# A change to a kernel

A Trainium2 kernel in Tile. Each change is traced through the code before it is run; then its result is given, and at the end why.

## The inputs

From the reference program:

~~~python
D_MODEL = 1024
BATCH = 1
SEQ = 1024
DEPTH = 1
CHUNK = 64
Q_BLOCK = 128
A_HEADS = 8
A_HEAD_DIM = 64
A_WIDTH = A_HEADS * A_HEAD_DIM
IDX_HEADS = 4
IDX_DIM = 64
TOPK_MAX = 256
REL_BUCKETS = 32
REL_MAX_DIST = 128
SSM_GROUPS = 16
SSM_GROUP_CH = 16
SSM_WIDTH = SSM_GROUPS * SSM_GROUP_CH
SSM_STATE = 64
DT_MIN = 0.001
DT_MAX = 0.1
MEM_TOKENS = 256
MEM_HEADS = 4
MEM_HEAD_DIM = 64
MEM_WIDTH = MEM_HEADS * MEM_HEAD_DIM
N_BRANCHES = 3
FFN_DIM = 2816
NORM_EPS = 1e-6
IN_SPLITS = (A_WIDTH, A_HEAD_DIM, A_HEAD_DIM, IDX_HEADS * IDX_DIM, IDX_DIM, IDX_HEADS,
             SSM_WIDTH, MEM_WIDTH, N_BRANCHES * D_MODEL)
W_IN_COLS = (A_WIDTH + 2 * A_HEAD_DIM + IDX_HEADS * IDX_DIM + IDX_DIM + IDX_HEADS
             + SSM_WIDTH + MEM_WIDTH + N_BRANCHES * D_MODEL)
kernel_name = 'hybrid_dsa_s5_memory_macaron_block'
~~~

The reference program's inputs, by name, type and shape:

~~~text
x: float32 [1, 1024, 1024]
mem: float32 [1, 256, 1024]
ffn1_norm: float32 [1, 1024]
ffn1_w_in: float32 [1, 1024, 5632]
ffn1_w_out: float32 [1, 2816, 1024]
mix_norm: float32 [1, 1024]
w_in: float32 [1, 1024, 4548]
a_q_gain: float32 [1, 64]
a_k_gain: float32 [1, 64]
rel_bias: float32 [32, 8]
w_o_a: float32 [1, 512, 1024]
ssm_lambda_re: float32 [1, 16, 64]
ssm_lambda_im: float32 [1, 16, 64]
ssm_log_dt: float32 [1, 16]
ssm_b_re: float32 [1, 16, 64, 16]
ssm_b_im: float32 [1, 16, 64, 16]
ssm_c_re: float32 [1, 16, 16, 64]
ssm_c_im: float32 [1, 16, 16, 64]
ssm_d: float32 [1, 256]
w_glu: float32 [1, 256, 2048]
mem_norm: float32 [1, 1024]
w_mem_kv: float32 [1, 1024, 512]
m_q_gain: float32 [1, 64]
m_k_gain: float32 [1, 64]
w_o_m: float32 [1, 256, 1024]
w_out: float32 [1, 1024, 1024]
ffn2_norm: float32 [1, 1024]
ffn2_w_in: float32 [1, 1024, 5632]
ffn2_w_out: float32 [1, 2816, 1024]
final_norm: float32 [1, 1024]
~~~

## The kernel

This version passes the check below. Parts that the changes do not touch are left out, as marked.

~~~python
from contextlib import ExitStack, contextmanager
import concourse.bass as bass
import concourse.tile as tile
from concourse import mybir
from concourse._compat import with_exitstack
F32 = mybir.dt.float32
F16 = mybir.dt.float16
BF = mybir.dt.bfloat16
I32 = mybir.dt.int32
AF = mybir.ActivationFunctionType
OP = mybir.AluOpType
AX = mybir.AxisListType
PSUM = bass.MemoryType.PSUM
DRAM = bass.MemoryType.DRAM
P = 128
S = 1024
D = 1024
ND = D // P
HT = 512
FFN = 2816
NF = FFN // P
EPS = 1e-6
SCALE_C, INV_C = float(204 << 23), float(254 << 23)
# ... lines 24 to 34 left out
ATT_ORDER = (0, 1, 2, 3, 4, 5, 6, 7)
# ... lines 36 to 54 left out
class Model:
# ... lines 56 to 60 left out
        self.dma, self.end = 0.0, 0.0
        self.wrote, self.used, self.last, self.slots, self.ring, self.free = {}, {}, {}, {}, {}, set()
        for n in self.ENGINES:
            setattr(self, n, Engine(self, n, getattr(nc, n)))
    def tile(self, t, bufs):
        ring = self.slots.setdefault(t.tensor.slot_key(), [])
        ring.append(t.tensor.name)
        if len(ring) > bufs:
            self.ring[t.tensor.name] = self.last.get(ring[-bufs - 1], 0.0)
        return t
# ... lines 71 to 92 left out
    def count(self, e, op, aps, acc):
        out, ins = aps[0], [a for a in aps[1:] if a is not acc]
        outs = [out] if acc is None else [out, acc]
        at = max([self.t[e]] + [self.ring.get(a.tensor.name, 0.0) for a in outs])
# ... lines 97 to 102 left out
        if op == "dma_start":
            self.t[e] = at + 0.06
            self.dma = max(self.dma, at) + 128 * max(out.free_size(), ins[0].free_size()) * 4 / 320e3
            end, e = self.dma + 2.2, "dma"
        else:
            end = self.t[e] = at + self.cost(e, op, out, ins) + (0.093 if acc is not None and e == "scalar" else 0.0)
# ... lines 109 to 123 left out
        self.threads, self.ev, self.fired, self.stream = [], {}, [], None
# ... lines 125 to 127 left out
    def add(self, gen, prio):
        self.threads.append([prio, self.t, None, gen])
# ... lines 130 to 140 left out
        m.end = self.t
# ... lines 142 to 171 left out
class Seg:
    def __init__(self, parts, nk, cols, rows=None, mul=1.0, base=None, k0=0):
        self.parts, self.nk, self.cols, self.rows, self.mul, self.base, self.k0 = parts, nk, cols, rows, mul, base, k0
        self.n = nk * cols
    def ready(self, t):
        return self.rows is None or self.rows.n >= self.k0 + self.nk and t >= self.rows.at[self.k0 + self.nk - 1]
    def cuts(self):
        n, m = (self.n, S) if self.rows is None else (self.nk, max(1, S // 2 // self.cols))
        return [(c, min(n, c + m)) for c in range(0, n, m)]
    def of_rows(self, a):
        return a[:, self.k0:self.k0 + self.nk]
class WBlock:
    def __init__(self, kb, segs, uses):
        self.kb, self.segs, self.uses = kb, segs, uses
        self.n = sum(g.n for g in segs)
        self.stage, self.at = 0, 0.0
# ... lines 188 to 199 left out
        self.f = nc.tile(kb.wst.tile([P, self.n], F32, name="wf", tag="wf"), 2)
# ... lines 201 to 225 left out
    def scale(self, g):
# ... lines 227 to 233 left out
        g.s, g.inv = t[:, 1:2], t[:, 2:3]
# ... lines 235 to 241 left out
        self.inv = self.segs[0].inv
    def split(self, g, c0, c1):
# ... lines 244 to 247 left out
        hl = self.parts[:, 2 * g.o:2 * g.o + 2 * n]
        h, l = hl[:, 0:n], hl[:, n:2 * n]
        g.hl = hl.rearrange("p (j k c) -> p j k c", j=2, k=g.nk)
# ... lines 251 to 258 left out
        self.hl = self.segs[0].hl
# ... lines 260 to 262 left out
    def go(self, mark=None):
# ... lines 264 to 269 left out
        end, m.end = m.end, 0.0
        f(*a)
        self.stage += 1
        self.at, m.end = m.end, max(end, m.end if f == self.split else 0.0)
class Stream:
# ... lines 275 to 277 left out
    def add(self, blocks):
        for b in blocks:
            self.pos[id(b)] = len(self.blocks)
            self.blocks.append(b)
    def begin(self, w, segs=None):
        i = self.pos[id(w)]
        if i > self.seen + 1:
            yield f"block{i - 1}"
        if i > self.seen:
            assert i == self.seen + 1
            self.seen = i
            self.sched.ev[f"block{i}"] = self.sched.t
        w.go(None if segs is None else ("split", segs - 1))
    @staticmethod
    def end(w):
        w.uses -= 1
# ... lines 294 to 305 left out
class Rows:
    def __init__(self, kb, nk, tag, pool=None):
        self.kb, self.nk, self.tag, self.pool, self.t = kb, nk, tag, pool, {}
        self.inv = kb.const.tile([P, nk], F32, name=tag + "i")
        self.inv2 = kb.const.tile([P, nk], F32, name=tag + "j")
        self.n, self.at, self.late = 0, {}, []
    def put(self, k, src, unit=None):
        self.late += [self.steps(k, src, unit)]
        self.more()
# ... lines 315 to 319 left out
    def steps(self, k, src, unit):
        kb, nc = self.kb, self.kb.nc
        t = kb.small.tile([P, 3], F32, name="rsc", tag="rsc", bufs=4)
        hl = self.t[k] = self.pool.tile([P, 2, S], F16, name=self.tag, tag=f"{self.tag}{k}")
# ... lines 324 to 326 left out
        inv = self.inv[:, k:k + 1]
# ... lines 328 to 335 left out
        self.n, self.at[k] = k + 1, nc.t["vector"] + 0.12
    def x(self, half):
        return lambda i, k: self.t[k][:, i, half * HT:(half + 1) * HT]
class Builder:
    def __init__(self, ctx, tc):
        self.ctx, self.tc, self.nc = ctx, tc, Model(tc.nc)
        en = ctx.enter_context
        self.const = en(tc.tile_pool(name="const", bufs=1))
        self.small = en(tc.tile_pool(name="small", bufs=2))
        self.wst = en(tc.tile_pool(name="wst", bufs=2))
        self.whl = en(tc.tile_pool(name="whl", bufs=3))
        self.tmp = en(tc.tile_pool(name="tmp", bufs=2))
        self.ps = None
        self.dram = en(tc.tile_pool(name="dram", bufs=1, space=DRAM))
        self.sched = Sched(self.nc)
        self.stream = self.sched.stream = Stream(self.sched)
# ... lines 352 to 367 left out
    def psum(self, name, mm, ms, lg=0, ao=0):
        with self.tc.tile_pool(name=name, bufs=1, space=PSUM) as self.ps:
# ... lines 370 to 374 left out
    def mm(self):
        return self.bank("mm")
    def ms(self):
        return self.bank("ms")
    def t2(self, name):
        return self.nc.tile(self.tmp.tile([P, HT], F32, name=name, tag="t2", bufs=4), 4)
    def pow2(self, t, a, s):
        nc = self.nc
        nc.vector.tensor_scalar(a.bitcast(I32), t.bitcast(I32), 24, 23, op0=OP.logical_shift_right,
                                op1=OP.logical_shift_left)
# ... lines 385 to 389 left out
        nc.vector.tensor_scalar(y.bitcast(I32), v.bitcast(I32), 1, None, op0=OP.logical_shift_right)
# ... lines 391 to 468 left out
    def load_x(self, pool, xa, xd, xt, gains):
# ... lines 470 to 489 left out
        def scale(t):
# ... lines 491 to 547 left out
    def norm_split(self, xa, half, ss, gi, name):
# ... lines 549 to 555 left out
        for k in range(ND + 1):
# ... lines 557 to 560 left out
            if k:
                o = hv[:, k - 1, :, half * HT:(half + 1) * HT]
                nc.scalar.activation(o[:, 0], hs[k - 1], AF.Copy)
                nc.vector.tensor_tensor(o[:, 1], hs.pop(k - 1), o[:, 0], op=OP.subtract)
# ... lines 565 to 567 left out
    def square_add(self, ss, x, first):
# ... lines 569 to 571 left out
        else:
            sq = self.t2("sq")
            nc.scalar.activation(sp(sq), x, AF.Square)
            nc.vector.tensor_tensor(ss, ss, sq, op=OP.add)
    def matmul3(self, out, w, x, nk, swap=False, ks=None):
        nc = self.nc
        for k in range(nk) if ks is None else ks:
            for i, (a, b) in enumerate(((0, 0), (1, 0), (0, 1)) if swap else ((0, 0), (0, 1), (1, 0))):
                nc.tensor.matmul(out, w(a, k), x(b, k), start=k == 0 and i == 0, stop=k == nk - 1 and i == 2)
# ... lines 581 to 588 left out
    def ffn_blocks(self, w_in, w_out, gi, rows):
        a = [WBlock(self, [Seg([(0, w_in[:, f * P:(f + 1) * P]), (P, w_in[:, FFN + f * P:FFN + (f + 1) * P])], ND, 2 * P,
                               base=self.ginv[:, gi:gi + 1])], 2) for f in range(NF)]
        return a, [self.out_block(w_out[:, d * P:(d + 1) * P], rows, 2) for d in range(ND)]
    def out_block(self, w, rows, uses):
        n = rows.nk - 2
        cuts = ((0, n), (n, 2))
        return WBlock(self, [Seg([(0, w[k0 * P:(k0 + nk) * P])], nk, w.shape[1], rows, mul=0.5, k0=k0)
                             for k0, nk in cuts], uses)
    def ffn_in(self, name, pool, a, rows, xa, before=None):
        nc = self.nc
        hv = self.hview(xa)
        gt = {}
        for i, (f, half) in enumerate(self.head_order(NF)):
# ... lines 603 to 605 left out
            yield from self.stream.begin(w)
            g, u = self.mm(), self.mm()
            for j, out in ((0, g), (1, u)):
                for k0 in range(0, ND, 4):
                    self.matmul3(out, lambda i, k: w.hl[:, i, k, j * P:(j + 1) * P],
                                 lambda i, k: hv[:, k, i, half * HT:(half + 1) * HT], ND, ks=range(k0, k0 + 4))
                    if j * 4 + k0 < 8:
                        yield None
            self.stream.end(w)
# ... lines 615 to 617 left out
            if half == 0:
                gt[f] = pool.tile([P, 2, HT], F32, name="gt", tag="gt", bufs=2)
            si = self.t2("si")
            nc.scalar.activation(si, g, AF.Silu, scale=w.inv)
            nc.vector.scalar_tensor_tensor(gt[f][:, half], u, w.inv, si, op0=OP.mult, op1=OP.mult)
            if half == 1:
                rows.put(f, gt[f].rearrange("p h t -> p (h t)"))
                rows.flush()
            yield None
    def out_stage(self, blocks, rows, new_xo, xd_in, per, m, done):
# ... lines 628 to 632 left out
        order = self.tail_order(ND, m)
        x_in(*order[0])
        for i, (d, half) in enumerate(order):
            w = blocks[d // per]
            c = (d % per) * P
            yield from self.stream.begin(w, 1)
            acc, end = self.mm(), self.bank("lg")
            x, t = rows.x(half), xo.pop((d, half))
            g = w.segs[0]
            cuts = [0, g.nk // 3, 2 * g.nk // 3, g.nk] if g.nk > 8 else [0, g.nk]
            for k0, k1 in zip(cuts, cuts[1:]):
                self.matmul3(acc, lambda i, k: g.hl[:, i, k, c:c + P], x, g.nk, ks=range(k0, k1))
                yield None
            nc.vector.scalar_tensor_tensor(t, acc, g.inv, t, op0=OP.mult, op1=OP.add)
            yield from self.stream.begin(w)
            g1 = w.segs[1]
            self.matmul3(end, lambda i, k: g1.hl[:, i, k, c:c + P], lambda i, k: x(i, g1.k0 + k), g1.nk)
            self.stream.end(w)
            if i + 1 < len(order):
                x_in(*order[i + 1])
            yield from done(d, half, end, g1, t)
    def keep_x(self, name, xa, ss, xd_out):
        nc = self.nc
        def done(d, half, acc, w, xo):
            nc.vector.scalar_tensor_tensor(xa[:, d, :, half], sp(acc), w.inv, sp(xo), op0=OP.mult, op1=OP.add)
            nc.sync.dma_start(sp(xd_out[d, half]), xa[:, d, :, half])
            self.square_add(ss[half], xa[:, d, :, half], d == 0)
# ... lines 660 to 663 left out
    def bias_strip(self, rel_bias, pool):
# ... lines 665 to 669 left out
        io = pool.tile([P, P], I32, name="rio")
        nc.gpsimd.iota(io, pattern=[[1, P]], base=1 - P, channel_multiplier=1)
# ... lines 672 to 681 left out
        br = self.dram.tile([8, 384], F32, name="brow")
# ... lines 683 to 687 left out
        self.strip = self.dram.tile([P, 8, 256], F32, name="strip")
        for h in range(0, 8, 2):
            pt = self.ms()
            nc.tensor.matmul(pt, flip, up[:, h:h + 2].rearrange("p h n -> p (h n)"), start=True, stop=True)
            o = self.t2("ro")
            nc.scalar.activation(o, pt, AF.Copy, scale=self.ca[:, 0:1])
# ... lines 694 to 701 left out
    def key_parts(self, pool, k, n, out, scale=None):
        nc = self.nc
        kh = pool.tile([P, n, 2, 2, 64], F16, name="kh", tag="kh")
        for j in range(2):
            if scale is None:
                nc.scalar.activation(kh[:, :, 0, j], k, AF.Copy)
                nc.vector.tensor_tensor(kh[:, :, 1, j], k, kh[:, :, 0, j], op=OP.subtract)
            else:
                nc.scalar.activation(kh[:, :, 0, j], k, AF.Copy, scale=scale)
                nc.vector.scalar_tensor_tensor(kh[:, :, 1, j], k, scale, kh[:, :, 0, j], op0=OP.mult, op1=OP.subtract)
        yield "dep"
        for j in range(2):
# ... lines 714 to 720 left out
            nc.scalar.activation(o, src, AF.Copy)
            yield None
    def mem_kv(self, pool, mem, w):
        nc = self.nc
        t = pool.tile([P, 2, D], F32, name="mt")
# ... lines 726 to 739 left out
        for k in range(0, ND, 2):
# ... lines 741 to 745 left out
            for j in range(2):
                nc.scalar.activation(mT[:, k + j], pt[:, j * 256:(j + 1) * 256], AF.Copy,
                                     scale=self.gcol[:, 4, k + j:k + j + 1])
# ... lines 749 to 754 left out
        self.mk = self.dram.tile([P, 2, 4, 2, P], F16, name="mk")
        self.mv = self.dram.tile([P, 2, 2, 256], F16, name="mv")
        for j in range(2):
            for i in range(2):
# ... lines 759 to 762 left out
                nc.scalar.activation(o, pt[:, 0:256], AF.Copy)
# ... lines 764 to 773 left out
        nc.scalar.activation(self.junk(HT), mv.rearrange("p i c -> p (i c)"), AF.Square, accum_out=sv)
        yield "dep"
        self.cross_pow2(sv, 1, self.mvs)
        nc.vector.tensor_scalar(self.mvs[:, 2:3], self.mvs[:, 0:1], INV_MUL, None, op0=OP.mult)
        mvp = kt.rearrange("p i h d -> p (i h d)").bitcast(F16).rearrange("p (j i c) -> p j i c", j=2, i=2)
        nc.scalar.activation(mvp[:, 0], mv, AF.Copy, scale=self.mvs[:, 1:2])
        nc.vector.scalar_tensor_tensor(mvp[:, 1], mv, self.mvs[:, 1:2], mvp[:, 0], op0=OP.mult, op1=OP.subtract)
# ... lines 781 to 798 left out
    def s5_params(self, pool):
        nc = self.nc
        NQ, L, C = 8, 8, 16
        dr = lambda n, sh: self.dram.tile(sh, F32, name="s5" + n)
# ... lines 803 to 847 left out
        nc.scalar.activation(cth, th, AF.Sin, scale=0.5)
# ... lines 849 to 890 left out
        for q in range(0, NQ, 2):
# ... lines 892 to 895 left out
            o = self.t2("bo")
            nc.scalar.activation(o, pt, AF.Copy)
# ... lines 898 to 981 left out
    def query_turn(self, xh, out):
        nc = self.nc
        for i0 in range(0, xh.shape[1], 8):
# ... lines 985 to 987 left out
            nc.scalar.activation(out(i0), pt.rearrange("p (t h n) -> p t h n", t=2, h=4), AF.Copy)
            yield None
    def tok_unit(self, w, n, tok):
        yield from self.stream.begin(w)
        o = self.mm()
        for k0 in range(0, ND, 4):
            self.matmul3(o[:, 0:n], tok, lambda i, k: w.hl[:, i, k, 0:n], ND, swap=True, ks=range(k0, k0 + 4))
            if k0 == 0:
                yield None
        self.stream.end(w)
        return o
    def feat_unit(self, w, c0, hv, half):
        yield from self.stream.begin(w)
        o = self.mm()
        for k0 in range(0, ND, 4):
            self.matmul3(o, lambda i, k: w.hl[:, i, k, c0:c0 + P], lambda i, k: hv[:, k, i, half * HT:(half + 1) * HT], ND,
# ... lines 1004 to 1006 left out
        self.stream.end(w)
        return o
    def idx_main(self, w, hv):
        nc = self.nc
        for half in range(2):
# ... lines 1012 to 1014 left out
            for i in range(4):
# ... lines 1016 to 1020 left out
                nc.vector.tensor_scalar(self.wi[:, 1, t], ss[:, 1:2].to_broadcast([P, 4]), INV_MUL / 16, w.inv,
# ... lines 1022 to 1024 left out
                nc.scalar.activation(x[:, :, 0], ov, AF.Copy, scale=ss[:, 2:3])
                nc.vector.scalar_tensor_tensor(x[:, :, 1], ov, ss[:, 2:3], x[:, :, 0], op0=OP.mult, op1=OP.subtract)
                nc.scalar.activation(self.kf[:, t], o[:, 256:320], AF.Copy)
                nc.scalar.activation(self.junk(64), o[:, 256:320], AF.Square, accum_out=self.kss[:, t:t + 1])
                nc.scalar.activation(self.wi[:, 0, t], o[:, 320:324], AF.Copy, scale=w.inv)
# ... lines 1030 to 1034 left out
    def idx_side(self, pool, w):
# ... lines 1036 to 1046 left out
        nc.vector.tensor_scalar(sc[:, 2:3], sc[:, 0:1], INV_MUL, w.inv, op0=OP.mult, op1=OP.mult)
        nc.vector.scalar_tensor_tensor(self.wi[:, 0], self.wi[:, 0], sc[:, 2:3], self.wi[:, 1], op0=OP.mult, op1=OP.mult)
        yield "dep"
        yield from self.key_parts(pool, self.kf, 8, lambda p: kT[:, p], scale=sc[:, 1:2])
        yield "dep"
        for b in TOPK_ORDER:
            W = P * (b + 1)
            wk = self.wk[b]
            for c0 in range(0, W, HT):
                c1 = min(W, c0 + HT)
                n = c1 - c0
                for h in range(4):
# ... lines 1059 to 1061 left out
                    r = self.t2("sr")
# ... lines 1063 to 1084 left out
    def topk_act(self):
# ... lines 1086 to 1088 left out
        tile_ = lambda nm, dt=F32: self.mx.tile([P, n], dt, name="ka" + nm)
        thr, low, d, u, acc, wc = tile_("thr", I32), tile_("low", I32), tile_("d", I32), tile_("u"), tile_("acc"), tile_("wc")
# ... lines 1091 to 1095 left out
        for k in [None] + list(range(30, -1, -1)):
            for i, b in enumerate(blocks):
                if k is None:
                    yield f"score{b}"
                nc.scalar.activation(self.junk(P * (b + 1)), self.wk[b], AF.Sign, bias=tf[:, i:i + 1], scale=-1.0,
# ... lines 1101 to 1130 left out
    def topk_dve(self):
        nc = self.nc
        thr, cnt, u, d = {}, {}, {}, {}
        for b in TOPK_DVE:
            thr[b], d[b] = (self.mx.tile([P, 1], I32, name=f"k{x}{b}") for x in "td")
            cnt[b], u[b] = (self.mx.tile([P, 1], F32, name=f"k{x}{b}") for x in "cu")
# ... lines 1137 to 1176 left out
    def s5_main(self, w, hv):
        nc = self.nc
        h5 = hv.rearrange("p k j (n s) -> p k j s n", s=8)
        for j in range(8):
            o = yield from self.tok_unit(w, 256, lambda i, k: h5[:, k, i, j])
            nc.scalar.activation(self.us[:, :, 7 - j], o[:, 0:256].rearrange("p (g c) -> p g c", c=16), AF.Copy,
                                 scale=w.inv)
# ... lines 1184 to 1186 left out
    def s5_side(self, pool, rows):
# ... lines 1188 to 1195 left out
        for e in range(2):
            for f in range(2):
                e4 = 2 * e + f
                us = self.us[:, 4 * e4:4 * e4 + 4]
                if e4 < 3:
                    fetch(e4 + 1)
                t = tabs.pop(e4)
# ... lines 1203 to 1207 left out
                for g in range(4):
                    nc.tensor.transpose(pt[:, g * P:(g + 1) * P], us[:, g].rearrange("p j c -> p (j c)"), self.ident)
                nc.scalar.activation(ut.rearrange("p g n -> p (g n)"), pt, AF.Copy)
# ... lines 1211 to 1249 left out
                nc.scalar.activation(g1, g1, AF.Tanh, scale=GELU_B)
                ys = us.rearrange("p g j c -> p (g j c)").rearrange("p (i g c) -> p g i c", i=8, g=4)
# ... lines 1252 to 1254 left out
                nc.scalar.activation(ys, v4(g1), AF.Copy)
# ... lines 1256 to 1258 left out
            for i0 in range(0, 8, 4):
                pt = self.ms()
                for i in range(4):
                    for f in range(2):
                        ys = self.us[:, 8 * e + 4 * f:8 * e + 4 * f + 4].rearrange("p g j c -> p (g j c)")
                        nc.tensor.matmul(pt[64 * f:64 * f + 64, i * P:(i + 1) * P], ys[:, (i0 + i) * 64:(i0 + i + 1) * 64],
                                         self.ident, start=True, stop=True)
                nc.scalar.activation(yv[:, i0:i0 + 4], pt.rearrange("p (s n) -> p s n", s=4), AF.Copy)
                yield None
            rows.put(e, yt)
# ... lines 1269 to 1271 left out
    def heads_main(self, w, hv, nh, name, v=None):
        nc = self.nc
        for half in range(2):
# ... lines 1275 to 1280 left out
            for i in range(4):
                t = 4 * half + i
                o = yield from self.tok_unit(w, P if v is not None else 256, lambda j, k: hv[:, k, j, t * P:(t + 1) * P])
                nc.scalar.activation(x[:, i * nh:(i + 1) * nh].rearrange("p h d -> p (h d)"), o[:, 0:nh * 64],
                                     AF.Copy, scale=w.inv)
                if v is not None:
                    nc.scalar.activation(v[:, t], o[:, 64:P], AF.Copy, scale=w.inv)
# ... lines 1288 to 1291 left out
    def heads_side(self, kT, v, outs):
        nc = self.nc
        for half in range(2):
            yield f"kv.{half}"
            x = self.hx.pop(("kv", half))
# ... lines 1297 to 1299 left out
            yield from self.key_parts(self.hp, x, 4, lambda p: kT[:, p, half * HT:(half + 1) * HT])
        self.cross_pow2(self.vss, 8, self.vs)
        nc.vector.tensor_scalar(self.vs[:, 2:3], self.vs[:, 0:1], INV_MUL, None, op0=OP.mult)
        t = self.t2("vp").bitcast(F16)
        tv = t.rearrange("p (t j d) -> p t j d", t=8, j=2)
        nc.scalar.activation(tv[:, :, 0], v, AF.Copy, scale=self.vs[:, 1:2])
        nc.vector.scalar_tensor_tensor(tv[:, :, 1], v, self.vs[:, 1:2], tv[:, :, 0], op0=OP.mult, op1=OP.subtract)
# ... lines 1307 to 1309 left out
        for name, out in outs:
            for half in range(2):
                yield f"{name}.{half}"
                x = self.hx.pop((name, half))
# ... lines 1314 to 1316 left out
                nc.scalar.activation(xh[:, :, 0], x, AF.Copy)
# ... lines 1318 to 1323 left out
    def prob_turn(self, pT, p, cols):
        nc = self.nc
        for k0 in range(0, len(cols), 4):
# ... lines 1327 to 1332 left out
            nc.scalar.activation(hi, pt, AF.Copy, scale=P_SCALE)
            nc.vector.scalar_tensor_tensor(lo, pt, P_SCALE, hi, op0=OP.mult, op1=OP.subtract)
    def out_parts(self, oh, o, z):
# ... lines 1336 to 1339 left out
        on = self.t2("on")[:, 0:nh * 64].rearrange("p (h d) -> p h d", h=nh)
        nc.vector.tensor_tensor(on, o.rearrange("p (h d) -> p h d", h=nh), z[:, :, None].to_broadcast([P, nh, 64]),
                                op=OP.mult)
        nc.scalar.activation(oh[:, 0], on, AF.Copy)
        nc.vector.tensor_tensor(oh[:, 1], on, oh[:, 0], op=OP.subtract)
    def out_turn(self, oh, dst):
# ... lines 1346 to 1352 left out
        nc.scalar.activation(dst.rearrange("p a n -> p (a n)"), pt[:, 0:n * P], AF.Copy)
    def mem_attention(self, pool, qT):
# ... lines 1355 to 1360 left out
        def logits(t):
            sm = self.small.tile([P, 2, 4], F32, name="msm", tag="msm", bufs=6)
            pe = nc.tile(pool.tile([P, 4, 256], F32, name="mp", tag="mp", bufs=3), 3)
            for j in range(2):
# ... lines 1365 to 1370 left out
                for r in range(2):
                    h = 2 * j + r
                    nc.vector.tensor_scalar(pe[:, h], lg[:, r * 256:(r + 1) * 256], 1.0, UNDER, op0=OP.mult, op1=OP.max,
                                            accum_out=sm[:, 0, h:h + 1])
            nc.vector.tensor_scalar(sm[:, 0], sm[:, 0], self.cm[:, 2:3], None, op0=OP.mult)
            st[t] = pe, sm
        def exps(t):
            pe, sm = st[t]
            for h in range(4):
                nc.scalar.activation(pe[:, h], pe[:, h], AF.Exp, bias=sm[:, 0, h:h + 1], scale=self.cm[:, 1:2],
                                     accum_out=sm[:, 1, h:h + 1])
        def turn(t):
            pe, sm = st[t]
            pT = pool.tile([P, 2, 8, P], F16, name="mpT", tag="mpT", bufs=2)
            self.prob_turn(pT, pe.rearrange("p h n -> p (h n)"), range(0, S, P))
            st[t] = pT, sm
        def mix(t):
            pT, sm = st[t]
# ... lines 1389 to 1393 left out
            self.out_parts(oh, o, sm[:, 1])
        def out(t):
            self.out_turn(st.pop(t), qT[:, t])
        yield from self.in_turn(S // P, logits, exps, turn, mix, out)
        self.sched.fire("om")
        yield None
    def attention(self, strip, xf, qT, kT, v):
        nc = self.nc
        part = lambda i, n=S: xf[:, i * HT:i * HT + n]
# ... lines 1403 to 1408 left out
        units = [(b, range(h, h + n)) for b in ATT_ORDER for n in (8 // (b + 1) if b != 2 else 2,) for h in range(0, 8, n)]
        def logits(i):
            b, heads = units[i]
# ... lines 1412 to 1414 left out
            if heads[0] == 0:
                zs[b] = self.small.tile([P, 8], F32, name="zs", tag="zs", bufs=4)
            lg = {}
            for j, h in enumerate(heads):
                sm = self.small.tile([P, 4], F32, name="asm", tag="asm", bufs=20)
                e0 = j * W if b != 2 else j * HT
# ... lines 1421 to 1425 left out
                for e, k0, m in pieces:
                    if e // HT not in lg:
                        lg[e // HT] = self.bank("lg")
                    o = lg[e // HT][:, e % HT:e % HT + m]
# ... lines 1430 to 1435 left out
                for c, (e, k0, m) in enumerate(pieces):
                    src, dst, mx = lg[e // HT][:, e % HT:e % HT + m], pe[:, e:e + m], sm[:, c:c + 1]
                    if c == 0:
                        nc.vector.tensor_tensor_reduce(dst, src, strip[:, h, 256 - m:256], 1.0, UNDER, op0=OP.add,
                                                       op1=OP.max, accum_out=mx)
                    else:
                        nc.vector.tensor_scalar(dst, src, 1.0, UNDER, op0=OP.mult, op1=OP.max, accum_out=mx)
                if c == 0:
                    nc.vector.tensor_scalar(sm[:, 3:4], sm[:, 0:1], self.ca[:, 2:3], None, op0=OP.mult)
                else:
                    if c == 2:
                        nc.vector.tensor_tensor(sm[:, 0:1], sm[:, 0:1], sm[:, 1:2], op=OP.max)
                    nc.vector.tensor_scalar(sm[:, 3:4], sm[:, 0:1], sm[:, c:c + 1], self.ca[:, 2:3], op0=OP.max, op1=OP.mult)
                todo.append((pe[:, e0:e0 + W], sm[:, 3:4], zs[b][:, h:h + 1]))
            st[i] = pe
        def exps(i):
            while todo:
                a, m, z = todo.pop(0)
                nc.scalar.activation(a, a, AF.Exp, bias=m, scale=self.ca[:, 1:2], accum_out=z)
        def turn(i):
            b, heads = units[i]
            pe, W = st.pop(i), P * (b + 1)
# ... lines 1458 to 1460 left out
            for j in range(len(heads)):
                e0 = j * W if b != 2 else j * HT
                cols += [e0 + (n - P * (b + 1 - k) if k > b - 2 else 256 + k * P) for k in range(b + 1)]
            self.prob_turn(pT, pe, cols)
        def mix(i):
            b, heads = units[i]
            pT = st.pop((i, "T"))
            if heads[0] == 0:
                st["o"] = self.bank("ao")
            o = st["o"]
            for j, h in enumerate(heads):
                self.matmul3(o[:, h * 64:(h + 1) * 64], lambda a, k: pT[:, a, j * (b + 1) + k], lambda a, k: vp[:, k, a], b + 1)
            if h == 7:
                oh = part(10 + len(done) % 2, HT).bitcast(F16).rearrange("p (j h d) -> p j h d", j=2, h=8)
                done.append(b)
                self.out_parts(oh, o, zs.pop(b))
                st["oh"] = b, oh
        def out(i):
            if "oh" in st:
                b, oh = st.pop("oh")
                self.out_turn(oh, qT[:, b])
                if b == ATT_ORDER[3]:
                    self.sched.fire("oa.0")
        masks = lambda i: f"mask{units[i][0]}" if units[i][0] >= 2 and units[i][1][0] == 0 else None
        yield from self.in_turn(len(units), logits, exps, turn, mix, out, masks)
        self.sched.fire("oa.1")
        yield None
    def in_turn(self, n, logits, exps, turn, mix, out, need=None):
        t = self.nc.t
        read, end, turned, mixed = {}, {}, {}, {}
        for i in range(n + 4):
# ... lines 1492 to 1497 left out
                read[i] = t["vector"] + LAG
                yield None
            if 0 <= i - 2 < n:
                yield end[i - 2]
                turn(i - 2)
                turned[i - 2] = max(t["scalar"], t["vector"]) + LAG
            if i < n:
                exps(i)
                end[i] = t["scalar"] + LAG
            if 0 <= i - 4 < n:
                yield mixed[i - 4]
                out(i - 4)
            if 0 <= i - 3 < n:
                yield turned[i - 3]
                mix(i - 3)
                mixed[i - 3] = max(t["scalar"], t["vector"]) + LAG
            yield None
    def mixer_blocks(self, w_in, w_glu, w_o_a, w_o_m, w_out, gi):
        base = self.ginv[:, gi:gi + 1]
        col = lambda c0, c1, uses, mul=1.0: WBlock(self, [Seg([(0, w_in[:, c0:c1])], ND, c1 - c0, mul=mul, base=base)], uses)
        w = dict(qi=WBlock(self, [Seg([(0, w_in[:, 640:964])], ND, 324, base=base)], 8),
                 kv=col(512, 640, 8), qa=[col(0, 256, 8), col(256, 512, 8)], u=col(964, 1220, 8), qm=col(1220, 1476, 8),
                 g0=[col(1476 + 256 * i, 1476 + 256 * (i + 1), 4, 0.5) for i in range(4)])
# ... lines 1521 to 1536 stand in the diff
        en = ExitStack()
        mx = self.mx = en.enter_context(tc.tile_pool(name="mx", bufs=1))
        qS = mx.tile([P, 8, 8, P], F16, name="qS")
        kS = mx.tile([P, 2, S], F16, name="kS")
        v = mx.tile([P, 8, 64], F32, name="v")
        qmS = mx.tile([P, 8, 4, P], F16, name="qmS")
        self.masks, self.wk = {}, {b: mx.tile([P, P * (b + 1)], F32, name=f"wk{b}") for b in range(2, 8)}
        self.pick, self.rank = mx.tile([P, S], F16, name="pick"), mx.tile([P, S], F16, name="rank")
        self.bit30 = mx.tile([P, 1], I32, name="bit30")
        b30 = mx.tile([P, 1], F32, name="b30")
        nc.vector.memset(b30, -(2.0 ** 30))
        nc.vector.tensor_copy(self.bit30, b30)
        self.diag_mask = mx.tile([P, P], BF, name="dmask")
        nc.gpsimd.memset(self.diag_mask, 0.0)
        nc.gpsimd.memset(self.diag_mask[0:64, 64:P], NEG)
# ... lines 1552 to 1558 stand in the diff
                self.kf = pool.tile([P, 8, 64], F32, name="kf")
                yield from self.idx_side(pool, w["qi"])
            yield "qm"
            hx.close()
            w["y"].pool = pool = yx.enter_context(tc.tile_pool(name="yr", bufs=1))
            self.us = pool.tile([P, 16, 8, 16], F32, name="us")
            sched.fire("us")
            with tc.tile_pool(name="ma", bufs=1) as pool:
                yield from self.mem_attention(pool, qmS)
            with tc.tile_pool(name="s5", bufs=1) as pool:
                yield from self.s5_side(pool, w["y"])
            self.at = yx.enter_context(tc.tile_pool(name="at", bufs=1)).tile([P, 12 * HT], F32, name="at")
            sched.fire("at")
            yield None
        def sparse():
            yield "at"
            yield from self.attention(self.us.rearrange("p g i c -> p (g i c)"), self.at, qS, kS, v)
        sched.add(side(), 1)
        sched.add(sparse(), 1.1)
        qa_out = lambda j: lambda half, i: qS[:, 4 * half + i:4 * half + i + 2, 4 * j:4 * j + 4]
        qm_out = lambda half, i: qmS[:, 4 * half + i:4 * half + i + 2]
        sched.add(self.heads_side(kS, v, [("qa0", qa_out(0)), ("qa1", qa_out(1)), ("qm", qm_out)]), 2)
        def gate(b, c, j, d):
            for half in range(2):
                p = yield from self.feat_unit(b, c, hv, half)
                t = self.t2("gt")
                nc.scalar.activation(t, p, AF.Tanh, scale=b.inv)
                nc.gpsimd.tensor_scalar(t, t, 1.0, None, op0=OP.add)
                nc.sync.dma_start(gd[j, d, half], t)
                yield None
        def gates():
            for d in range(ND):
                yield from gate(w["g0"][d // 2], (d % 2) * P, 0, d)
            for d in range(ND):
                for j in range(2):
                    yield from gate(w["g12"][d], j * P, j + 1, d)
            yield "u"
            sched.fire("gates")
            yield None
        sched.add(gates(), 4)
        sched.add(self.topk_act(), 0.9)
        sched.add(self.topk_dve(), 2.5)
        yield from self.idx_main(w["qi"], hv)
        yield from self.heads_main(w["kv"], hv, 1, "kv", v)
        for j in range(2):
            yield from self.heads_main(w["qa"][j], hv, 4, f"qa{j}")
        yield from self.heads_main(w["qm"], hv, 4, "qm")
# ... lines 1606 to 1688 stand in the diff
        yield from self.out_stage(w["out"], w["m"], new_xo, xd_in, 2, 4, self.keep_x("3", xa, ss, xd_out))
        en.close()
    def final(self, xa, ss, gb, out):
        nc = self.nc
        xt = xa.rearrange("p k a h t -> p (k a h t)").rearrange("p (i n) -> p i n", i=S // P)
        late = []
        def turn(d, half, xn):
            pt = self.bank("lg")
            for i in range(4):
                nc.tensor.transpose(pt[:, i * P:(i + 1) * P], xn[:, i * P:(i + 1) * P], self.ident)
            nc.scalar.activation(xt[:, 4 * half:4 * half + 4, d * P:(d + 1) * P], pt.rearrange("p (i n) -> p i n", i=4), AF.Copy)
            if d == ND - 1:
                pt = self.ms()
                for i in range(4):
                    nc.tensor.matmul(pt[:, i:i + 1], ss[half][:, i * P:(i + 1) * P], self.ones[:, 0:1], start=True, stop=True)
                v = self.small.tile([P, 4], F32, name="nv", tag="nv", bufs=2)
                y = self.small.tile([P, 4], F32, name="ny", tag="ny", bufs=2)
                nc.vector.tensor_scalar(v, pt[:, 0:4], 1.0 / D, EPS, op0=OP.mult, op1=OP.add)
                self.rsqrt(y, v, "n")
                for i in range(4):
                    t = 4 * half + i
                    nc.vector.scalar_tensor_tensor(xt[:, t], xt[:, t], y[:, i:i + 1], gb, op0=OP.mult, op1=OP.mult)
                    (nc.sync if i % 2 == 0 else nc.scalar).dma_start(out[t * P:(t + 1) * P], xt[:, t])
        def done(d, half, acc, w, xo):
            if late:
                turn(*late.pop())
            xn = self.t2("xn")
            nc.vector.scalar_tensor_tensor(xn, acc, w.inv, xo, op0=OP.mult, op1=OP.add)
# ... lines 1717 to 1719 left out
        def rest():
            turn(*late.pop())
        return done, rest
@with_exitstack
def tile_hybrid_block(ctx, tc, x, mem, ffn1_norm, ffn1_w_in, ffn1_w_out, mix_norm, w_in, a_q_gain, a_k_gain, rel_bias,
                      w_o_a, ssm_lambda_re, ssm_lambda_im, ssm_log_dt, ssm_b_re, ssm_b_im, ssm_c_re, ssm_c_im, ssm_d,
                      w_glu, mem_norm, w_mem_kv, m_q_gain, m_k_gain, w_o_m, w_out, ffn2_norm, ffn2_w_in, ffn2_w_out,
                      final_norm, out):
    ctx.enter_context(tc.manual_schedule())
    kb = Builder(ctx, tc)
    nc, const, sched, stream = kb.nc, kb.const, kb.sched, kb.stream
    ctx.enter_context(kb.psum("ps", 3, 2, 2, 1))
    xa = const.tile([P, ND, 2, 2, HT // 2], F32, name="xa")
    nc.free.add(xa.tensor.name)
    ss = [const.tile([P, HT], F32, name=f"ss{h}") for h in range(2)]
    xd = [kb.dram.tile([ND, 2, P, HT], F32, name=f"xd{i}") for i in range(3)]
    for n in ("vs", "mvs"):
# ... lines 1737 to 1744 left out
    mw, order = kb.mixer_blocks(w_in[0], w_glu[0], w_o_a[0], w_o_m[0], w_out[0], 1)
    stream.add(a1 + b1 + order + a2 + b2)
    st, ld = ExitStack(), ExitStack()
    pa = st.enter_context(tc.tile_pool(name="g1", bufs=1))
    g1.pool = pa
    lp = ld.enter_context(tc.tile_pool(name="ld", bufs=1))
# ... lines 1751 to 1756 left out
    a1[0].go("load")
    for i in range(4, 8):
        x_in(nc.sync, i)
        if i == 5:
            a1[1].go("load")
    def setup():
        yield from kb.load_x(lp, xa, xd[0], xt, gains)
        ld.close()
        kb.gga, kb.ca = kb.head_gains(a_q_gain, a_k_gain, "ga")
        kb.ggm, kb.cm = kb.head_gains(m_q_gain, m_k_gain, "gm")
        with tc.tile_pool(name="si", bufs=1) as pool:
            kb.s5_load(pool, ssm_lambda_re[0], ssm_lambda_im[0], ssm_log_dt[0], ssm_b_re[0], ssm_b_im[0], ssm_c_re[0],
                       ssm_c_im[0], ssm_d[0])
            with tc.tile_pool(name="sv", bufs=1) as pool:
                yield from kb.mem_kv(pool, mem[0], w_mem_kv[0])
            with tc.tile_pool(name="su", bufs=1) as pool:
                yield from kb.bias_strip(rel_bias, pool)
            with tc.tile_pool(name="sw", bufs=1) as pool:
# ... lines 1775 to 1777 left out
    def before(f):
        if f == 12 and g1.pool is pa:
            yield "setup"
            g1.pool = st.enter_context(tc.tile_pool(name="g2", bufs=1))
    def main():
        yield from kb.ffn_in("1", pa, a1, g1, xa, before)
        for h in range(2):
            sched.add(kb.norm_split(xa, h, ss, 1, "2"), 0)
        xo = lambda: pa.tile([P, 2, HT], F32, name="xo", tag="gt", bufs=2)[:, 0]
        yield from kb.out_stage(b1, g1, xo, xd[0], 1, 2, kb.keep_x("2", xa, ss, xd[1]))
        st.close()
        yield from kb.mixer(mw, xa, ss, xd[1], xd[2])
        with tc.tile_pool(name="g3", bufs=1) as pool:
            g2.pool = pool
            yield from kb.ffn_in("3", pool, a2, g2, xa)
            gb = pool.tile([P, 2, HT], F32, name="gb", tag="gt", bufs=2).rearrange("p h t -> p (h t)")
            nc.scalar.dma_start(gb, final_norm.to_broadcast([P, D]))
            xo = lambda: kb.t2("xo")
            done, rest = kb.final(xa, ss, gb, out[0])
# ... lines 1797 to 1801 left out
_INS = ["x", "mem", "ffn1_norm", "ffn1_w_in", "ffn1_w_out", "mix_norm", "w_in", "a_q_gain", "a_k_gain", "rel_bias",
        "w_o_a", "ssm_lambda_re", "ssm_lambda_im", "ssm_log_dt", "ssm_b_re", "ssm_b_im", "ssm_c_re", "ssm_c_im",
        "ssm_d", "w_glu", "mem_norm", "w_mem_kv", "m_q_gain", "m_k_gain", "w_o_m", "w_out", "ffn2_norm",
# ... lines 1805 to 1826 left out
~~~

## The check

Each version is built for the chip and then run in the instruction-level simulator with its race detector on. The run must end, and the outputs must be finite and agree with the reference within bounds. A version can fail by a data race, a semaphore race, a deadlock, NaN or inf, wrong values, a read of memory that it has not written, or a refusal by the build. The simulator fills memory that was never written with NaN and refuses most reads of bytes that still belong to an earlier tile. Tile gives a tile its slot at its first write; tiles of one tag take their slots in the order in which the code first writes them, while other ready work may be reordered; a deadlock over slots is found when the kernel is built.

## Change 1, to the kernel above

~~~diff
--- before.py
+++ after.py
@@ -1521,16 +1521,15 @@
         w["y"], w["m"] = Rows(self, 2, "y"), Rows(self, ND, "m")
         w["go"] = [WBlock(self, [Seg([(0, w_glu[:, 256 * i:256 * (i + 1)]), (256, w_glu[:, D + 256 * i:D + 256 * (i + 1)])],
                                      2, HT, w["y"], mul=0.25),
-                                 Seg([(0, w_o_m[:, 256 * i:256 * (i + 1)])], 2, 256, base=self.mvs[:, 2:3])], 4)
+                                 Seg([(0, w_o_m[:, 256 * i:256 * (i + 1)])], 2, 256, base=self.mvs[:, 2:3]),
+                                 Seg([(0, w_o_a[:, 256 * i:256 * (i + 1)])], 4, 256, base=self.vs[:, 2:3])], 4)
                    for i in range(4)]
         w["g12"] = [WBlock(self, [Seg([(P * j, w_in[:, 1476 + D * (j + 1) + P * i:1476 + D * (j + 1) + P * (i + 1)])
                                        for j in range(2)], ND, 2 * P, mul=0.5, base=base)], 4)
                     for i in range(ND)]
-        w["oa"] = [WBlock(self, [Seg([(0, w_o_a[:, HT * i:HT * (i + 1)])], 4, HT, base=self.vs[:, 2:3])], 8)
-                   for i in range(2)]
         w["out"] = [self.out_block(w_out[:, 256 * i:256 * (i + 1)], w["m"], 4) for i in range(4)]
         order = [w["qi"], w["kv"], w["qa"][0], w["g0"][0], w["qa"][1], w["g0"][1], w["qm"]] + w["g0"][2:] + [w["u"]]
-        return w, order + w["g12"] + w["go"] + w["oa"] + w["out"]
+        return w, order + w["g12"] + w["go"] + w["out"]
     def mixer(self, w, xa, ss, xd_in, xd_out):
         nc, tc, sched = self.nc, self.tc, self.sched
         hv = self.hview(xa)
@@ -1552,7 +1551,6 @@
         hx, yx = ExitStack(), ExitStack()
         self.hp = hx.enter_context(tc.tile_pool(name="hp", bufs=1))
         self.qh, self.hx, self.hq = {}, {}, []
-        md = self.dram.tile([ND, 2, P, HT], F32, name="md")
         gd = self.dram.tile([3, ND, 2, P, HT], F32, name="gd")
         def side():
             with tc.tile_pool(name="ix", bufs=1) as pool:
@@ -1606,83 +1604,54 @@
         yield "us"
         yield from self.s5_main(w["u"], hv)
         yield "gates"
+        yield "oa.1"
         nc.free.discard(xa.tensor.name)
-        units = mx.tile([P, 4, 4], F32, name="units")
-        om = lambda half: lambda i, k: qmS[:, 4 * half:4 * half + 4, 2 * k + i]
-        tl, xf = {}, xa.rearrange("p k a h t -> p (k a h t)")
-        def g_in(n):
-            if n < 2 * ND:
-                tl[n] = [xf[:, (2 * (n % 4) + j) * HT:(2 * (n % 4) + j + 1) * HT] for j in range(2)]
-                for j in range(2):
-                    nc.gpsimd.dma_start(tl[n][j], gd[j + 1, n // 2, n % 2])
-        g_in(0)
-        for d in range(ND):
-            go = w["go"][d // 2]
-            glu, wo = go.segs
-            c = (d % 2) * P
-            for half in range(2):
-                yield from self.stream.begin(go)
-                gb, ga = self.mm(), self.mm()
-                self.matmul3(gb, lambda i, k: glu.hl[:, i, k, 256 + c:256 + c + P], w["y"].x(half), 2)
-                self.matmul3(ga, lambda i, k: glu.hl[:, i, k, c:c + P], w["y"].x(half), 2)
-                sb, po = self.t2("sb"), self.t2("po")
-                nc.scalar.activation(sb, gb, AF.Tanh, scale=glu.inv)
-                nc.vector.scalar_tensor_tensor(sb, sb, 1.0, ga, op0=OP.add, op1=OP.mult)
-                yield None
-                t1, t2 = tl.pop(2 * d + half)
-                g_in(2 * d + half + 1)
-                nc.gpsimd.tensor_tensor(sb, t1, sb, op=OP.mult)
-                u = units[:, d // 2]
-                if d % 2 == 0 and half == 0:
-                    nc.vector.tensor_copy(u[:, 0:1], glu.inv)
-                    nc.vector.tensor_scalar(u[:, 1:2].bitcast(I32), glu.inv.bitcast(I32), -1.0, INV_C, op0=OP.mult, op1=OP.add)
-                    nc.vector.tensor_tensor(u[:, 2:3], u[:, 1:2], wo.inv, op=OP.mult)
-                pm = self.mm()
-                self.matmul3(pm, lambda i, k: wo.hl[:, i, k, c:c + P], om(half), 2)
-                self.stream.end(go)
-                nc.scalar.activation(po, pm, AF.Copy, scale=u[:, 2:3])
-                nc.gpsimd.tensor_tensor(po, t2, po, op=OP.mult)
-                nc.gpsimd.tensor_tensor(sb, sb, po, op=OP.add)
-                nc.sync.dma_start(md[d, half], sb)
-                yield None
-        nc.free.add(xa.tensor.name)
-        yield "oa.1"
         yx.close()
         pool = en.enter_context(tc.tile_pool(name="m3", bufs=1))
         w["m"].pool = pool
-        ml = {}
-        def m_in(n):
+        heads = lambda t, half: lambda i, k: t[:, 4 * half:4 * half + 4, 2 * k + i]
+        gates, mt, xf = {}, {}, xa.rearrange("p k a h t -> p (k a h t)")
+        def g_in(n):
             if n < 2 * ND:
-                d, half = divmod(n, 2)
-                if half == 0:
-                    ml[d] = pool.tile([P, 2, HT], F32, name="mt", tag="mt", bufs=3)
-                    nc.gpsimd.dma_start(ml[d], md[d].rearrange("h p t -> p h t"))
-                ml[d, half] = self.t2("ml")
-                nc.gpsimd.dma_start(ml[d, half], gd[0, d, half])
-        m_in(0)
-        oa = lambda half: lambda i, k: qS[:, 4 * half:4 * half + 4, 2 * k + i]
+                gates[n] = xf[:, (n % 5) * 3 * HT:(n % 5 + 1) * 3 * HT].rearrange("p (j t) -> p j t", j=3)
+                nc.gpsimd.dma_start(gates[n], gd[:, n // 2, n % 2].rearrange("j p t -> p j t"))
+        g_in(0)
+        g_in(1)
         for n in range(2 * ND):
             d, half = divmod(n, 2)
+            b = w["go"][d // 2]
+            glu, wm, wa = b.segs
+            c = (d % 2) * P
             w["m"].more()
             if n == 2 * ND - 1:
                 w["out"][0].go(("split", 0))
-            m_in(n + 1)
-            b = w["oa"][d // 4]
-            c = (d % 4) * P
             yield from self.stream.begin(b)
-            po = self.mm()
-            self.matmul3(po, lambda i, k: b.hl[:, i, k, c:c + P], oa(half), 4)
+            gb, ga = self.mm(), self.mm()
+            self.matmul3(gb, lambda i, k: glu.hl[:, i, k, 256 + c:256 + c + P], w["y"].x(half), 2)
+            self.matmul3(ga, lambda i, k: glu.hl[:, i, k, c:c + P], w["y"].x(half), 2)
+            g_in(n + 2)
+            ta, tg, tm = (gates[n][:, j] for j in range(3))
+            sb, sm = self.t2("sb"), self.t2("sm")
+            nc.scalar.activation(sb, gb, AF.Tanh, scale=glu.inv)
+            nc.vector.scalar_tensor_tensor(sb, sb, 1.0, ga, op0=OP.add, op1=OP.mult)
+            nc.vector.scalar_tensor_tensor(sb, sb, glu.inv, tg, op0=OP.mult, op1=OP.mult)
+            yield None
+            pm, po = self.mm(), self.mm()
+            self.matmul3(pm, lambda i, k: wm.hl[:, i, k, c:c + P], heads(qmS, half), 2)
+            nc.vector.scalar_tensor_tensor(sm, pm, wm.inv, tm, op0=OP.mult, op1=OP.mult)
+            nc.gpsimd.tensor_tensor(sb, sb, sm, op=OP.add)
+            self.matmul3(po, lambda i, k: wa.hl[:, i, k, c:c + P], heads(qS, half), 4)
             self.stream.end(b)
-            t0, mt = ml.pop((d, half)), ml[d]
-            u = units[:, d // 2]
-            if d % 2 == 0 and half == 0:
-                nc.vector.tensor_tensor(u[:, 3:4], u[:, 1:2], b.inv, op=OP.mult)
-            nc.vector.tensor_tensor(t0, t0, po, op=OP.mult)
-            nc.vector.scalar_tensor_tensor(mt[:, half], t0, u[:, 3:4], mt[:, half], op0=OP.mult, op1=OP.add)
+            if half == 0:
+                mt[d] = pool.tile([P, 2, HT], F32, name="mt", tag="mt", bufs=3)
+            m = mt[d][:, half]
+            nc.vector.scalar_tensor_tensor(m, po, wa.inv, ta, op0=OP.mult, op1=OP.mult)
+            nc.gpsimd.tensor_tensor(m, m, sb, op=OP.add)
             if half == 1:
-                w["m"].put(d, mt.rearrange("p h t -> p (h t)"), u[:, 0:1])
+                w["m"].put(d, mt[d].rearrange("p h t -> p (h t)"))
             yield None
         w["m"].flush()
+        nc.free.add(xa.tensor.name)
         new_xo = lambda: self.t2("xo")
         for h in range(2):
             sched.add(self.norm_split(xa, h, ss, 2, "3"), 0)
~~~

### Trace

1. The diff, in order.
 a. `mixer_blocks`: each `w["go"]` block gains a third `Seg` of `w_o_a` (nk 4, 256 columns, base `self.vs[:, 2:3]`). `w["oa"]` is deleted and leaves the returned order.
 b. DRAM tile `md` is removed.
 c. `yield "oa.1"` moves ahead of all gate work. The GLU/memory loop, `units` and the `md` store are removed.
 d. `yx.close()` and pool `m3` now precede the only remaining loop. `g_in` fills five slots of 3*HT in `xf`.
 e. The merged loop uses PSUM tag `mm`, t2 tiles `sb` and `sm`, tag `mt`, and rows `w["y"]`, `qmS`, `qS`.
 f. `put` loses its unit argument. `nc.free.add` moves after `flush`.

2. Does the bigger block fit `wst` and `whl`? The new `n` is 2*512 + 2*256 + 4*256 = 2560. A tag takes its largest tile, and `out_block` of an FFN already has 22*128 = 2816. The F32 tile and the fp16 parts (2n) therefore grow no slot. The scale tile of `scale(g)` is in lines left out, so its ring depth for three segments cannot be traced.

3. Is `self.vs[:, 2:3]` written before a go block is scaled? `heads_side` writes it after `kv`, before its q heads. `begin` admits blocks in list order. `u` precedes `g12`, which precedes `go`, and main reaches `u` only after `yield "us"`, fired by `side` after `yield "qm"`. Where "qm" is fired is not printed; `vs` is written well before the `qm` heads, so nothing printed points to an early read.

4. Does waiting for "oa.1" earlier stall the generators? `sparse` waits for "at", which `side` fires after `s5_side`. `side` needs "qm" and main's `us` output, and main has passed "gates" by then. `attention` needs `masks`, made by other threads. None of the printed waits asks for a go block, so "oa.1" can fire.

5. Gate staging. `xf` holds 8*2*2*256 = 8192 floats per partition and the slots use 5*1536 = 7680. Trip 0 has loads 0 and 1 and issues 2 into slot 2. Trip 3 issues 5 into slot 0, whose reads ended at trip 0. Trip 13 issues 15 into slot 0; trips 14 and 15 skip by `if n < 2 * ND`. `gd[:, d, half]` viewed "p j t" keeps partitions in dim 0 and matches [128, 3, 512]. The former `hv` contents of `xa` were last read by the `gates` thread and `s5_main`, both traced earlier, so Tile orders the overwrite. Rebinding `gates` to a dict is harmless: the generator was already created and does not use that name.

6. Arithmetic. Formerly the sum was kept in units of `glu.inv`, and `put(..., u[:, 0:1])` restored it. Now `sb` is multiplied by `glu.inv` and `tg`, `pm` by `wm.inv` and `tm`, `po` by `wa.inv` and `ta`. Slots j = 0, 1, 2 are attention, GLU and memory, as formerly with `gd[0]`, `gd[1]`, `gd[2]`. Column offset c = (d % 2)*128 stays inside 256. The value agrees, and `put` without a unit is the form `ffn_in` uses.

7. Engines and PSUM. GpSimd reads `sb`, `sm` and `m`, all SBUF, so the rule in the Trainium skill's page on PSUM that GpSimd cannot touch it is kept. Each vector op has at most one PSUM input. `mm` has three banks: trip 0 takes gb, ga, pm, then po in gb's bank, after the Tanh that reads gb was traced. That ring turns.

8. Where do the bytes of `w["y"].x(half)` live? `side` sets `w["y"].pool = pool = yx.enter_context(tc.tile_pool(name="yr", bufs=1))`, and `Rows.steps` makes `self.t[k] = self.pool.tile(...)` from it. Both y tiles therefore belong to a pool on `yx`. The old GLU loop, the reader of these tiles, stood before `yx.close()`. The new order is `yield "oa.1"`, `yx.close()`, `m3` opened, and only then `self.matmul3(gb, ..., w["y"].x(half), 2)` for n = 0 to 15. All 16 trips read y after its pool was closed.

9. Does `m3` land on those bytes? `yr` holds `us` at 16*8*16*4 = 8192 bytes and two y tiles at 2*1024*2 = 4096 bytes: 16 KiB; `at` adds 12*512*4 = 24 KiB. `m3` holds `mt` at 3*4096 = 12 KiB and eight `m` tiles at 4 KiB = 32 KiB: 44 KiB. `hp` was closed before `yr` opened and `ix`, `ma`, `s5` are closed too, so `m3` starts where `yr` did if pools stack. With `us` first, `mt` slots 0 and 1 cover `us`, slot 2 covers y0, and an `m` tile covers y1.

10. What does that overlap do? A tile's release depends on all its accessors, so y0's release comes after the GLU matmuls of trip 15. A tile of `m3` over y gets its space at its first write and must wait for that release. By default each tile of `m3` waits for all users of the released pool, so the first to wait is `mt[0]`, first written at trip 0 by `scalar_tensor_tensor(m, po, ...)` on Vector. A row `m0` over y1, put after trip 1, would wait in the same way.

11. Can trip 15's matmuls run while Vector waits at trip 0? Trip 5 needs `mm` banks that earlier trips filled. The `po` of trip 0 is freed only by the blocked Vector write, and the `ga` and `pm` of later trips only by Vector ops behind it under `manual_schedule`. With three banks, PE stops within a trip or two and never reaches n = 15. Vector waits on PE's last y read while PE waits on Vector's PSUM reads: a cycle. Block readiness adds none, since y rows were complete.

12. Could it end otherwise? If the release were fixed at `yx.close()`, the `mt` or `m` writes would overwrite y beneath later matmuls, and the refusal would be a read of another tile's bytes. The printed lines do not show the builder's pool exit. The dependency of releases on all accessors favours the cycle.

13. Weighing. The gates, units, block sizes and events close. The certain fault is that `yx.close()` now precedes every read of `w["y"]`, while `m3` needs those bytes inside the same loop. The forecast is a deadlock over that space, found at the build; second is a refused read of bytes given to another tile.

Verdict before the run: it deadlocks (chance of passing: 4 in 100).

### Result

The version deadlocked.

~~~text
DeadlockException: Deadlock detected!
Tile wf_14939 (needed by I-14940, InstDMACopy from kernel.py::50) is waiting for a slot of tag 'wf' (without tag= or offset=, a tile's tag is its name) of pool 'wst' (bufs=2); all of that tag's slots are held by wf_14188, wf_14648.
Tile mm_14701 (needed by I-14710, InstMatmult from kernel.py::50) is waiting for a slot of tag 'mm' (without tag= or offset=, a tile's tag is its name) of pool 'ps' (bufs=3); all of that tag's slots are held by mm_14654, mm_14679, mm_14700.
If the tiles on a line above must be live at the same time, raise bufs= for their tag or give some of them another tag.
  line 1791, in kernel: with _tile.TileContext(nc) as tc:
~~~

## Trying a fix

Steps 8 to 11 found it: `mm_14654`, held, fits the `po` whose Vector read writes `mt`, while PE stops at `mm_14701`. Repair: keep `yr` open under `m3`, separate `us` from it, and stage `mt` in `xf` to save space.

~~~diff
--- before.py
+++ after.py
@@ -1559,5 +1559,6 @@
             yield "qm"
             hx.close()
-            w["y"].pool = pool = yx.enter_context(tc.tile_pool(name="yr", bufs=1))
+            w["y"].pool = en.enter_context(tc.tile_pool(name="yr", bufs=1))
+            pool = yx.enter_context(tc.tile_pool(name="yu", bufs=1))
             self.us = pool.tile([P, 16, 8, 16], F32, name="us")
             sched.fire("us")
@@ -1614,5 +1615,5 @@
         def g_in(n):
             if n < 2 * ND:
-                gates[n] = xf[:, (n % 5) * 3 * HT:(n % 5 + 1) * 3 * HT].rearrange("p (j t) -> p j t", j=3)
+                gates[n] = xf[:, (n % 3) * 3 * HT:(n % 3 + 1) * 3 * HT].rearrange("p (j t) -> p j t", j=3)
                 nc.gpsimd.dma_start(gates[n], gd[:, n // 2, n % 2].rearrange("j p t -> p j t"))
         g_in(0)
@@ -1644,5 +1645,6 @@
             self.stream.end(b)
             if half == 0:
-                mt[d] = pool.tile([P, 2, HT], F32, name="mt", tag="mt", bufs=3)
+                m0 = (9 + 2 * (d % 3)) * HT
+                mt[d] = xf[:, m0:m0 + 2 * HT].rearrange("p (h t) -> p h t", h=2)
             m = mt[d][:, half]
             nc.vector.scalar_tensor_tensor(m, po, wa.inv, ta, op0=OP.mult, op1=OP.mult)
~~~

The y rows keep 8 KiB below `m3`, which now holds only the 32 KiB of `m` rows: 40 KiB against 44 before. Three gate slots and three `mt` slots take 15*512 = 7680 of 8192 floats in `xf`; load n + 2 replaces trip n - 1, already traced. `yx` closes before `m3` opens, so nesting holds. The risk left is the unprinted scale ring for three segments, and shifted issue order. A pass is likelier than not. Chance of passing: 72 in 100.

The patched version passed the check.

The pass shows that the patch as a whole removes the deadlock: with `yr` open under `m3`, no write into `m3` waits for a read of y. It was not run on a chip. It gives up two of the five gate slots, though loads still run two trips ahead. No run tested the move of `mt` into `xf` alone, so its need is not proven. The scale ring named as a risk rested on left-out lines and held.

## Why change 1 failed

The deciding rule comes from Tile's documented behaviour: by default, each tile of a pool on the bytes of a released pool waits for all of that pool's users before its first write. Before the change, the GLU loop ended ahead of `yx.close()` and its results went out through `md`, so no read of y stood behind a write into `m3`.

On a chip. The build stops while the instructions are being ordered, so no program exists and nothing reaches a chip.

The trace in hindsight. The forecast was right. Step 8 decided it, with steps 10 and 11 carrying it to the cycle. Step 9's layout was conditional: "if pools stack" and the cover of y0 by slot 2 are not printed. The instruction ids place the blocked write in a trip with `half == 0`. Step 4's "main has passed "gates" by then" is unproven by the printed waits, but harmless. The result settles step 12: the cycle came, found at the build, and not a refused read. Steps 2 and 3 rested partly on left-out lines. The patched version keeps y open for the whole loop and passes, which bears the cause out. The message itself names only the waits for `wf` and `mm` slots; the wait for the reads of y is inferred from the code and the instruction ids.

To carry over. When a change moves a pool's close ahead of a loop, list every tile of that pool the loop still reads, and check whether a pool opened in its place has a first write inside the same loop that must wait for those reads. It is a deadlock when a later one of those reads cannot run until that write has.
